# A change to a kernel

A Trainium2 kernel in raw Bass. Each change is traced through the code before it is run; then its result is given, and at the end why.

## The inputs

From the reference program:

~~~python
D_MODEL = 1024
BATCH = 1
SEQ = 256
DEPTH = 1
N_MEM = 256
GRID_W = 64
EPS = 1e-6
ATT_HEADS = 8
ATT_KV_HEADS = 2
ATT_HEAD_DIM = 64
ATT_Q_DIM = ATT_HEADS * ATT_HEAD_DIM
ATT_KV_DIM = ATT_KV_HEADS * ATT_HEAD_DIM
ATT_BLOCK = 128
ROPE_THETA = 10000.0
ROPE_PAIRS_PER_AXIS = ATT_HEAD_DIM // 4
HG_HEADS = 4
HG_HEAD_K = 128
HG_HEAD_V = 128
HG_KEY_DIM = HG_HEADS * HG_HEAD_K
HG_VAL_DIM = HG_HEADS * HG_HEAD_V
HG_CHUNK = 32
MIX_WIDTH = ATT_Q_DIM + HG_VAL_DIM
IN_SPLITS = (ATT_Q_DIM, ATT_KV_DIM, ATT_KV_DIM, HG_KEY_DIM, HG_KEY_DIM, HG_KEY_DIM, HG_VAL_DIM, HG_VAL_DIM)
N_IN = ATT_Q_DIM + 2 * ATT_KV_DIM + 3 * HG_KEY_DIM + 2 * HG_VAL_DIM
X_HEADS = 4
X_HEAD_DIM = D_MODEL // X_HEADS
D_FF = 2816
CONV_W = 3
CHUNK = 64
Q_BLOCK = 128
RMS_EPS = 1e-6
MAX_STREAM_OFFSET_CHUNKS = 512
DA_HEADS = 8
DA_HEAD_DIM = 64
DA_QK_WIDTH = DA_HEADS * 2 * DA_HEAD_DIM
DA_V_DIM = 2 * DA_HEAD_DIM
DA_V_WIDTH = DA_HEADS * DA_V_DIM
MLA_HEADS = 8
MLA_Q_RANK = 384
MLA_KV_RANK = 256
def setup_inputs(seed=0):
    out = dict(first_inputs(seed))
    for name, value in second_inputs(seed + 1).items():
        if name != "x":
            out[name + "_2"] = value
    return out
def setup_inputs(seed=0):
    import zlib
    import numpy as np
    out = dict(_drawn_inputs(seed))
    spreads = {}
    factors = {'q_norm_g': 8.0,
     'k_norm_g': 6.89,
     'conv_b': 3.45,
     'lambda_q1_2': 64.0,
     'lambda_k1_2': 5.265,
     'lambda_q2_2': 36.04,
     'lambda_k2_2': 27.048,
     'da_subln_2': 13.831,
     'q_a_norm_2': 8.0,
     'kv_a_norm_2': 4.694,
     'ln_ffn_post_2': 2.782}
    for name, (base, spread) in spreads.items():
        noise = np.random.default_rng([zlib.crc32(name.encode()), seed]).standard_normal(out[name].shape)
        drawn = base * np.exp(spread * noise) if base else spread * noise
        out[name] = jnp.asarray(drawn.astype(out[name].dtype))
    for name, factor in factors.items():
        out[name] = (out[name] * factor).astype(out[name].dtype)
    return out
~~~

## The kernel

This version passes the check below. Parts that the changes do not touch are left out, as marked.

~~~python
from contextlib import ExitStack
import numpy as np
import concourse.bass as bass
from concourse import mybir
F32 = mybir.dt.float32
F32R = mybir.dt.float32r
BF16 = mybir.dt.bfloat16
I32 = mybir.dt.int32
ALU = mybir.AluOpType
ACT = mybir.ActivationFunctionType
AX = mybir.AxisListType
P = 128
S = 256
D = 1024
KT = D // P
R = S // P
EPS = 1e-6
# ... lines 18 to 67 left out
    half = DA_DIM // 2
    t[:, C_INV:C_QROW] = np.float32(1) / np.power(
        np.float32(ROPE_THETA), np.arange(half, dtype=np.float32) * np.float32(2.0 / DA_DIM))
    for half in (0, P // 2):
# ... lines 72 to 79 left out
class Banks:
# ... lines 81 to 85 left out
    def take(self, pe, key, bank, readers=1):
# ... lines 87 to 91 left out
    def full(self, key):
        bank, use, _ = self.at[key]
        return self.filled[bank], use
    def empty_but_last(self, key):
        bank, _, done = self.at[key]
        return self.emptied[bank], done - 1
    def empty(self, key):
        bank, _, done = self.at[key]
        return self.emptied[bank], done
    def fill(self, key):
        return self.filled[self.at[key][0]]
    def release(self, key):
        return self.emptied[self.at[key][0]]
def build(nc, a, out):
    ctx = ExitStack()
    with ctx:
# ... lines 108 to 116 left out
        B, B_AT = [], []
# ... lines 118 to 126 left out
        TA, TB = (sb(n, [P, KT, 2, S], F32R) for n in ("ta", "tb"))
# ... lines 128 to 131 left out
        ROWG = sb("rowg", [P, D])
        SG = sb("sg", [P, 512])
        probs = sb("probs", [P, 4, R * S])
        probsT = sb("probsT", [P, 2, 2 * S])
        ST = sb("st", [P, 400])
        neghalf = sb("neghalf", [P, 32])
# ... lines 138 to 151 left out
        rows = v3(B[0], 0, R, D)
# ... lines 153 to 195 left out
        FF_TS = 4
        ffTs = {1: [pair(TA, 2 * g, 2) for g in range(FF_TS)], 2: [pair(TB, 2 * g, 2) for g in range(FF_TS)]}
# ... lines 198 to 206 left out
        bank = [ctx.enter_context(nc.psum_tensor(f"ps{i}", [P, 512], F32)) for i in range(8)]
        G, M = [0, 1, 2, 3], [4, 5, 6, 7]
        banks = Banks([sem(f"filled{i}") for i in range(8)], [sem(f"emptied{i}") for i in range(8)])
        stats = {}
# ... lines 211 to 220 left out
        lb_e, lb, lb_left, lb_max = stat(16), stat(8), stat(8), stat(8)
# ... lines 222 to 251 left out
        def s(name):
            if name not in named:
                named[name] = sem(name)
            return named[name]
# ... lines 256 to 427 left out
        def _(pe):
# ... lines 429 to 432 left out
            def products(o, l, r, start, stop, check=True):
                for n, (a_, b_) in enumerate(((0, 0), (0, 1), (1, 0))):
                    mm = pe.matmul(o, l[a_], r[b_], start=(start and n == 0), stop=(stop and n == 2),
                                   skip_group_check=not check)
                return mm
# ... lines 438 to 465 left out
            def gemm_rows(name, T, part=None, into=None):
# ... lines 467 to 470 left out
                for q in range(lo, end):
# ... lines 472 to 476 left out
                    for r, key in enumerate(keys):
# ... lines 478 to 486 left out
                        if q == count - 1:
                            mm.then_inc(banks.fill(key), 1)
                    piece_used(m, mm, keys[1] if q == count - 1 else None)
            def row_pass(names, T, r, held, then=()):
                then = dict(then)
                at = 0
                for name in names:
# ... lines 494 to 496 left out
                    for q in range(count):
# ... lines 498 to 515 left out
                        if q == count - 1:
                            mm.then_inc(banks.fill(key), 1)
                        if r == R - 1:
                            piece_used(m, mm, key if q == count - 1 else None)
            def xo_piece(k, r, held):
# ... lines 521 to 528 left out
                for c, key in enumerate(keys):
                    mm = products(bank[banks.at[key][0]][:, :], [t[:, k, r * P:(r + 1) * P] for t in oxT],
                                  [t[:, 0, c * 512:(c + 1) * 512] for t in w], k == 0, k == KT - 1)
                    if k == KT - 1:
                        mm.then_inc(banks.fill(key), 1)
# ... lines 534 to 540 left out
            def turn_rows(name, src, r, half, b, ready, readers):
# ... lines 542 to 547 left out
                mm.then_inc(banks.fill(key), 1)
# ... lines 549 to 561 left out
            def cols_half(name, T, half, js=(0, 1)):
                key = f"{name}.{half}"
                for j in js:
# ... lines 565 to 575 left out
                    if j == 1:
                        mm.then_inc(banks.fill(key), 1)
                    piece_used(m, mm, key if j == 1 else None)
            def turn(key, src, tiles, b, readers):
# ... lines 580 to 584 left out
                mm.then_inc(banks.fill(key), 1)
# ... lines 586 to 594 left out
            for r in range(R):
                for m in range(4):
# ... lines 597 to 602 left out
                    if r == R - 1:
                        mm.then_inc(banks.fill(f"pre_mix_g.{m}"), 1)
# ... lines 605 to 616 left out
            def level(n):
# ... lines 618 to 627 left out
                for b in range(2):
# ... lines 629 to 650 left out
                    mm.then_inc(banks.fill(key), 1)
# ... lines 652 to 678 left out
            for r in range(R):
# ... lines 680 to 688 left out
                mm.then_inc(banks.fill(key), 1)
# ... lines 690 to 698 left out
            def attend(name, units, ready, scores, values, spans, fill):
                for step in range(units + 2):
                    if step < units:
# ... lines 702 to 705 left out
                        scores(step, bank[M[step % 2]]).then_inc(banks.fill(key), 1)
                    run(*fill.get((step, "scored"), ()))
                    if 1 <= step <= units:
# ... lines 709 to 718 left out
                        mm.then_inc(banks.fill(key), 1)
                    run(*fill.get((step, "turned"), ()))
                    if step >= 2:
# ... lines 722 to 726 left out
                        mm.then_inc(banks.fill(key), 1)
                    run(*fill.get((step, "valued"), ()))
# ... lines 729 to 741 left out
            def scores1(p):
# ... lines 743 to 746 left out
                for r in range(R):
                    for i in range(2):
                        d = slice(i * ATT_DIM, (i + 1) * ATT_DIM)
                        done[i] = pe.matmul(bank[M[i]][:, r * S:(r + 1) * S], qT1[d, p, r * P:(r + 1) * P],
                                            kT1[d, p // 2, :], start=True, stop=True)
                for mm, key in zip(done, keys):
                    mm.then_inc(banks.fill(key), 1)
            def turn_probs1(p):
                for u in (2 * p, 2 * p + 1):
# ... lines 756 to 758 left out
                    for kt in range(2):
                        for r in range(R):
                            mm = pe.transpose(bank[b][:, kt * S + r * P:kt * S + (r + 1) * P],
                                              probs[:, u % 4, r * S + kt * P:r * S + (kt + 1) * P], ident)
                    mm.then_inc(banks.fill(f"att1.t{u}"), 1)
            def values1(p):
# ... lines 765 to 769 left out
                for kt in range(2):
                    for i in range(2):
                        d = slice(i * ATT_DIM, (i + 1) * ATT_DIM)
# ... lines 773 to 775 left out
                mm.then_inc(banks.fill(key), 1)
# ... lines 777 to 827 left out
            attend("attx", X_HEADS, readyx, by_rows(scoresx, (S, S)), valuesx, (S, S),
                   {(0, "scored"): [(cols_half, "w_xq1", hTx, 0, (0,))], (1, "scored"): [(cols_half, "w_xq1", hTx, 0, (1,))],
                    (1, "turned"): [(cols_half, "w_xq1", hTx, 1, (0,))], (2, "turned"): [(cols_half, "w_xq1", hTx, 1, (1,))],
                    (3, "valued"): [(xo_of, 0)], (4, "valued"): [(xo_of, 1)], (5, "valued"): [(xo_of, 2), (xo_of, 3)]})
            def ffn(f, T, second_pass, norm):
# ... lines 833 to 838 left out
                for it in range(2):
                    for r in range(R):
                        pe.wait_ge(*banks.empty(f"f{f}.in{it}.{r}"))
                    for j in range(2):
# ... lines 843 to 850 left out
                        mm.then_inc(banks.fill(key), 1)
                def up_split(i):
                    for j in range(2):
                        for c in range(2):
# ... lines 855 to 865 left out
                            mm.then_inc(banks.fill(key), 1)
                            piece_used(m, mm, key)
                def up(i):
                    if i >= SPLIT_FROM.get(f, FF_ITERS):
                        return up_split(i)
                    for j in range(2):
# ... lines 872 to 874 left out
                        for c in range(2):
                            m, w = next_piece(key)
                            for k in range(KT):
                                mm = products(o[:, c * S:(c + 1) * S], [t[:, k, :] for t in w],
                                              [t[:, k, :] for t in T], k == 0, k == KT - 1)
                            if c == 1:
                                mm.then_inc(banks.fill(key), 1)
                            piece_used(m, mm, key if c == 1 else None)
                held_down = {}
                def down_part(i, k, r, c):
                    if len(held_down[i]) == k:
                        held_down[i].append(next_piece(f"f{f}.d{i}"))
                    m, w = held_down[i][k]
                    return products(bank[M[2 * c + r]][:, :], [t[:, k, r * P:(r + 1) * P] for t in ffTs[f][i % FF_TS]],
                                    [t.rearrange("p a (c n) -> p a c n", c=2)[:, 0, c] for t in w],
                                    i == 0 and k == 0, i == FF_ITERS - 1 and k == 1, check=False)
                def down_pieces(i):
# ... lines 892 to 894 left out
                    held_down[i] = []
                    pe.wait_ge(s(f"ffn{f}_T"), i + 1)
                def down(i):
                    down_pieces(i)
                    for k in range(2):
                        for r in range(R):
                            for c in range(2):
                                mm = down_part(i, k, r, c)
                        piece_used(held_down[i][k][0], mm)
                def down_rows(i, r):
                    if r == 0:
                        down_pieces(i)
                    for k in range(2):
                        for c in range(2):
# ... lines 909 to 920 stand in the diff
                            mm = down_part(i, k, r, c)
                        mm.then_inc(banks.fill(key), 1)
                    for k in range(2):
                        used_at[held_down[i][k][0]] = banks.full(key)
                up(2)
                down(0)
                down(1)
# ... lines 928 to 937 left out
                last_down(0)
                down_rows(8, 1)
                down_rows(9, 1)
                return last_down
            last_down = ffn(1, hTf1, lambda then: xo_pass(1, held, then), "pre_ffn_g")
            def turn_second(r, half, b):
                return lambda: turn_sums("ln_mix_pre_2", "ffn1_added", r, half, b)
            last_down(1, {(0, 1): turn_second(0, 0, M[0]), (1, 0): turn_second(0, 1, M[2])})
# ... lines 946 to 980 left out
            def scores_da(h):
# ... lines 982 to 984 left out
                for r, n in enumerate((P, S)):
                    for i in range(2):
                        d = slice(i * DA_DIM, (i + 1) * DA_DIM)
                        pe.matmul(bank[M[i]][:, r * S:r * S + n], qaT[d, h, r * P:(r + 1) * P], kaT[d, h, 0:n],
                                  start=(r == 0), stop=False, skip_group_check=True)
                for i, key in enumerate(keys):
                    masked(bank[M[i]], i * DA_DIM, (i + 1) * DA_DIM).then_inc(banks.fill(key), 1)
            def turn_probs_da(h):
# ... lines 993 to 995 left out
                for r in range(R):
                    for kt in range(r + 1):
                        mm = pe.transpose(bank[M[2]][:, kt * S + r * P:kt * S + (r + 1) * P],
                                          probs[:, (2 * h + 1) % 4, r * S + kt * P:r * S + (kt + 1) * P], ident)
                mm.then_inc(banks.fill(key), 1)
            def values_da(h):
# ... lines 1002 to 1009 left out
                mm.then_inc(banks.fill(key), 1)
            def uq_nope(c, half):
# ... lines 1012 to 1017 left out
                for j in range(2):
                    o = bank[banks.at[key][0]][:, j * S:(j + 1) * S]
                    for i in range(Q_RANK // P):
                        mm = products(o, [t[:, i, j] for t in w], [t[:, i, :] for t in cqT],
                                      i == 0, i == Q_RANK // P - 1)
                mm.then_inc(banks.fill(key), 1)
# ... lines 1024 to 1028 left out
            def uq_rope(c, r):
# ... lines 1030 to 1036 left out
                for i in range(Q_RANK // P):
                    mm = products(o, [t[:, i, r * P:(r + 1) * P] for t in cqT],
                                  [t[:, i].rearrange("p h d -> p (h d)") for t in w], i == 0, i == Q_RANK // P - 1)
                mm.then_inc(banks.fill(key), 1)
                if r == 1:
                    piece_used(m, mm, key)
            def ukv_k(i):
                m, w = next_piece("ukv")
                for b in range(2):
                    key = f"ukv.{2 * i + b}"
                    banks.take(pe, key, next_g())
                    for j in range(2):
                        o = bank[banks.at[key][0]][:, j * S:(j + 1) * S]
                        for k in range(2):
                            mm = products(o, [t[:, k, 2 * b + j] for t in w], [t[:, k, :] for t in ckvT],
                                          k == 0, k == 1)
                    mm.then_inc(banks.fill(key), 1)
                piece_used(m, mm, key)
            def ukv_v(c):
                m, w = next_piece("ukv")
                for r in range(R):
                    key = f"ukv.v{c}{r}"
                    banks.take(pe, key, next_g())
                    for k in range(2):
                        mm = products(bank[banks.at[key][0]][:, :], [t[:, k, r * P:(r + 1) * P] for t in ckvT],
                                      [t[:, k].rearrange("p h d -> p (h d)") for t in w], k == 0, k == 1)
                    mm.then_inc(banks.fill(key), 1)
# ... lines 1064 to 1102 left out
            def scores_mla(p):
# ... lines 1104 to 1106 left out
                for r, n in enumerate((P, S)):
                    q = slice(r * P, (r + 1) * P)
# ... lines 1109 to 1111 left out
                for r, n in enumerate((P, S)):
                    q = slice(r * P, (r + 1) * P)
                    for i in range(2):
                        d = slice(i * MLA_ROPE, (i + 1) * MLA_ROPE)
                        pe.matmul(bank[M[i]][:, r * S:r * S + n], qrT[d, p, q], krT[d, 0:n],
                                  start=False, stop=False, skip_group_check=True)
                for i, key in enumerate(keys):
                    masked(bank[M[i]], i * MLA_ROPE, (i + 1) * MLA_ROPE).then_inc(banks.fill(key), 1)
            def turn_probs_mla(p):
                for u in (2 * p, 2 * p + 1):
# ... lines 1122 to 1124 left out
                    for r in range(R):
                        for kt in range(r + 1):
                            mm = pe.transpose(bank[b][:, kt * S + r * P:kt * S + (r + 1) * P],
                                              probs[:, u % 4, r * S + kt * P:r * S + (kt + 1) * P], ident)
                    mm.then_inc(banks.fill(f"mla.t{u}"), 1)
            def values_mla(p):
# ... lines 1131 to 1142 left out
                mm.then_inc(banks.fill(key), 1)
# ... lines 1144 to 1164 left out
            values_mla(3)
            for p in range(MLA_HEADS // 2):
                operand(2 * p, f"mla.o{p}")
            merge, leave = ("w_proj_b_20", "w_proj_b_21"), ("w_o_20", "w_o_21")
            held = []
            row_pass(merge, obT, 0, held)
            row_pass(merge, obT, 1, held, {2: lambda: turn_merged(0, 0, M[0]), 3: lambda: turn_merged(0, 1, M[1])})
# ... lines 1172 to 1178 stand in the diff
                for j, (_, loads) in enumerate(chunks[index[name]][1]):
                    for before in raw_before[name, j]:
                        sp.wait_ge(*lo_done(last_of[before]))
                    for dst, w in loads:
                        first = 0
                        if name == chunks[0][0] and j == 0:
                            first = P
                            sp.dma_start(dst[:, :, 0:first], w[:, 0:first].rearrange("(k p) n -> p k n", p=P)
                                         ).then_inc(s("first_piece_in"), 16)
                        sp.dma_start(dst[:, :, first:], w[:, first:].rearrange("(k p) n -> p k n", p=P)
                                     ).then_inc(raw_sem[name, j], 16)
            def row_gain(name, before=None):
                if before is not None:
                    sp.wait_ge(s(before), 4)
                sp.dma_start(ROWG[:, :], a[name].partition_broadcast(P)).then_inc(s("rowg"), 16)
# ... lines 1194 to 1202 left out
            for r in range(R):
                sp.dma_start(x[:, r, :], a["x"][r * P:(r + 1) * P, :]).then_inc(s(f"x_in{r}"), 16)
            load_all(names[:SLOTS])
            sp.dma_start(mem, a["mem"].rearrange("(r p) n -> p r n", p=P)).then_inc(s("mem_in"), 16)
            sp.dma_start(masks[:, :, :], a["masks"].rearrange("p (l n) -> p l n", n=BLOCK)).then_inc(s("masks_in"), 16)
            load_all(names[SLOTS:])
# ... lines 1209 to 1217 stand in the diff
            def step(ins):
                done[0] += 1
                ins.then_inc(s("pool_step"), 1)
                pool.wait_ge(s("pool_step"), done[0])
            def rstd(name, waits, ms, dim, r_out):
                for w in waits:
                    pool.wait_ge(*w)
                step(pool.tensor_scalar(ms, ms, 1.0 / dim, EPS, ALU.mult, ALU.add))
                pool.tensor_tensor(r_out, ms, neghalf[:, 0:ms.shape[1]], ALU.pow).then_inc(s(f"{name}_rstd"), 1)
            def rstd_of(name):
                rstd(name, [(s(f"{name}_sq"), R)], stats[name][0], DIM[name], stats[name][1])
            def rstd_post(name):
                pool.wait_ge(s(f"{name}_sq"), 4)
                m = stats[name][0]
                step(pool.tensor_tensor(m[:, 0:2], m[:, 0:2], m[:, 2:4], ALU.add))
                rstd(name, [], m[:, 0:2], D, stats[name][1])
            def rstd_rows(name, r):
                m, o = stats[name]
                m, more, o = m[:, r:r + 1], m[:, R + r:R + r + 1], o[:, r:r + 1]
                pool.wait_ge(s(f"{name}_sq"), 2 * r + 1)
                step(pool.tensor_scalar(m, m, 1.0 / D, EPS, ALU.mult, ALU.add))
                pool.wait_ge(s(f"{name}_sq"), 2 * (r + 1))
                step(pool.tensor_scalar(m, more, 1.0 / D, m, ALU.mult, ALU.add))
                pool.tensor_tensor(o, m, neghalf[:, 0:1], ALU.pow).then_inc(s(f"{name}_rstd"), 1)
            step(pool.memset(neghalf[:, :], -0.5))
            for r in range(R):
                sums, rstds = (t[:, r:r + 1] for t in stats["pre_mix_g"])
                rstd("pre_mix_g", [(s("pre_mix_g_sq"), r + 1)], sums, D, rstds)
# ... lines 1246 to 1259 left out
            for r in range(R):
# ... lines 1261 to 1263 left out
                for a_, b_ in ((0, 1), (1, 0)):
                    pool.tensor_tensor(zp[:, :, a_], zp[:, :, a_], tp[:, :, b_], ALU.add).then_inc(s("rope1_added"), 1)
# ... lines 1266 to 1268 left out
            for r in range(R):
                rstd_rows("w_xo", r)
                rstd_rows("pre_ffn_g", r)
            for name in ("ffn1", "ln_mix_pre_2"):
                for r in range(R):
                    rstd_rows(name, r)
            def rstd_oa(part):
                at = part * R * DA_HEADS // 2
                q = slice(at, at + R * DA_HEADS // 2)
                rstd("oa", [(s("oa_sq"), (part + 1) * R * DA_HEADS // 2)], stats["oa"][0][:, q], P,
                     stats["oa"][1][:, q])
            for n, name in enumerate(ROPE2_ORDER):
                if name == ("kr", 0, 0):
                    rstd("cq", [(s("cq_sq"), 2)], stats["cq"][0], Q_RANK, stats["cq"][1])
                    rstd("ckv", [(s("ckv_sq"), 2)], stats["ckv"][0], KV_RANK, stats["ckv"][1])
# ... lines 1284 to 1290 left out
                pool.tensor_tensor(o[:, :, 0], o[:, :, 0], t[:, :, 1], ALU.add).then_inc(s("rope2"), 1)
                pool.tensor_tensor(o[:, :, 1], o[:, :, 1], t[:, :, 0], ALU.add).then_inc(s("rope2"), 1)
# ... lines 1293 to 1297 left out
            for r in range(R):
                for c in range(2):
                    pool.wait_ge(*banks.empty(f"w_proj_a_2{c}.{r}"))
                    pool.wait_ge(s("gates"), 2 * r + 1)
                    q = slice(c * 512, (c + 1) * 512)
                    pool.tensor_tensor(merged[:, r, q], y_a[:, r, q], siga[:, r, q], ALU.mult
                                       ).then_inc(s("y_a_gated"), 1)
# ... lines 1305 to 1312 stand in the diff
            hi_at = [0]
            lent_after = {("w_proj_b_20", 3): banks.full(f"da.o{DA_HEADS - 1}"),
                          ("w_proj_b_21", 4): banks.full(f"mla.s{MLA_HEADS - 1}"),
                          ("w_proj_b_21", 5): banks.full(f"mla.s{MLA_HEADS - 1}"),
                          ("w_proj_b_21", 8): banks.full(f"mla.s{MLA_HEADS - 1}"),
                          ("w_proj_b_21", 6): banks.full(f"mla.o{MLA_HEADS // 2 - 1}"),
# ... lines 1319 to 1335 left out
            def pre_norm(name, src, waits, T, gain, between, added=None, before=None):
                if added:
                    before()
                for r in range(R):
                    if not added:
                        for w in waits[r]:
                            act.wait_ge(*w)
                        act.activation(rows[:, r, :], src[:, r, :], ACT.Square,
                                       accum_out=stats[name][0][:, r:r + 1]).then_inc(s(f"{name}_sq"), 1)
                    else:
                        for c in range(2):
                            act.wait_ge(s(added), 2 * r + c + 1)
                            q = slice(c * 512, (c + 1) * 512)
                            act.activation(rows[:, r, q], src[:, r, q], ACT.Square,
                                           accum_out=stats[name][0][:, 2 * c + r:2 * c + r + 1]
# ... lines 1351 to 1378 left out
            act.activation(lb_e, lb_e, ACT.Exp).then_inc(s("lb_exp"), 1)
# ... lines 1380 to 1426 left out
            for r in range(R):
                act.wait_ge(*banks.empty(f"aq.{r}"))
                act.wait_ge(*banks.empty(f"akv.{r}"))
                act.activation(rtmp[:, r * 640:(r + 1) * 640], qkv[:, r, 0:640], ACT.Square).then_inc(s("qk1_squares"), 1)
# ... lines 1431 to 1437 left out
            for half in range(2):
                for b in range(2):
                    act.wait_ge(*banks.empty(f"level6.{b}"))
                block = slice(half * BLOCK, (half + 1) * BLOCK)
# ... lines 1442 to 1444 left out
            for b in range(2):
                key = f"level7.{b}"
                act.wait_ge(*banks.full(key))
                for half in range(2):
                    block, other = (slice(i * BLOCK, (i + 1) * BLOCK) for i in (half, 1 - half))
# ... lines 1450 to 1459 left out
            for r in range(R):
                act.wait_ge(*banks.full(f"rec.{r}"))
                act.activation(recsq[:, r, :], bank[banks.at[f"rec.{r}"][0]][:, :], ACT.Square).then_inc(s("rec_squares"), 1)
            ahead(reached["level8"] + 2)
            def square_oa(h):
                act.wait_ge(*banks.empty(f"da.o{h}"))
                for r in range(R):
                    at = h // 4 * 8 + r * 4 + h % 4
                    act.activation(oa_square[:, r * P:(r + 1) * P], oa[:, r, h * P:(h + 1) * P], ACT.Square,
                                   accum_out=stats["oa"][0][:, at:at + 1]).then_inc(s("oa_sq"), 1)
            def attend(name, units, spans, fill):
                for step in range(units + 1):
                    if step < units:
# ... lines 1473 to 1478 left out
                        for r in range(R):
                            act.activation(probs[:, u % 4, r * S:r * S + spans[r]],
                                           bank[b][:, r * S:r * S + spans[r]], ACT.Exp,
                                           bias=smax[name][:, R * u + r:R * u + r + 1],
                                           accum_out=ssum[name][:, R * u + r:R * u + r + 1]
# ... lines 1484 to 1497 left out
                    for f, *args in fill.get(step, ()):
# ... lines 1499 to 1508 left out
            def exp1(p):
                for u in (2 * p, 2 * p + 1):
# ... lines 1511 to 1513 left out
                    for r in range(R):
                        act.activation(probs[:, u % 4, r * S:(r + 1) * S], bank[M[u % 2]][:, r * S:(r + 1) * S], ACT.Exp,
                                       bias=smax["att1"][:, R * u + r:R * u + r + 1],
                                       accum_out=ssum["att1"][:, R * u + r:R * u + r + 1]
# ... lines 1518 to 1531 left out
            def post(name, keys, first=0):
                for i, key in enumerate(keys, first):
                    act.wait_ge(*banks.full(key))
                    act.activation(rows[:, i % 2, (i // 2) * 512:(i // 2 + 1) * 512],
                                   bank[banks.at[key][0]][:, :], ACT.Square,
                                   accum_out=stats[name][0][:, i:i + 1]).then_inc(s(f"{name}_sq"), 1)
# ... lines 1538 to 1687 left out
            def rstd2(r):
                return stats["ln_mix_pre_2"][1][:, r:r + 1]
            ahead_of("ckvr", 1)
            for name, n in (("cq", Q_RANK), ("ckv", KV_RANK)):
                ahead_of("ckvr" if name == "cq" else "ka0", 3)
                for r in range(R):
# ... lines 1694 to 1697 left out
                    act.activation(lat_sq[:, at:at + n], bank[banks.at[key][0]][:, 0:n], ACT.Square,
                                   scale=rstd2(r), accum_out=stats[name][0][:, r:r + 1]).then_inc(s(f"{name}_sq"), 1)
# ... lines 1700 to 1734 left out
            def exp_da(h):
                if h >= 2:
                    act.wait_ge(*banks.full(f"da.t{h - 2}"))
                for u in (2 * h, 2 * h + 1):
                    act.wait_ge(s("da_max"), R * (u + 1))
                    for r, n in enumerate((P, S)):
                        act.activation(probs[:, u % 4, r * S:r * S + n], bank[M[u % 2]][:, r * S:r * S + n], ACT.Exp,
                                       bias=smax["da"][:, R * u + r:R * u + r + 1],
                                       accum_out=ssum["da"][:, R * u + r:R * u + r + 1]
# ... lines 1744 to 1781 left out
            def exp_mla(p):
                for u in (2 * p, 2 * p + 1):
# ... lines 1784 to 1786 left out
                    for r, n in enumerate((P, S)):
                        act.activation(probs[:, u % 4, r * S:r * S + n], bank[M[u % 2]][:, r * S:r * S + n], ACT.Exp,
                                       bias=smax["mla"][:, R * u + r:R * u + r + 1],
                                       accum_out=ssum["mla"][:, R * u + r:R * u + r + 1]
# ... lines 1791 to 1822 left out
            def gate_silu(i, g):
                key = f"f2.g{i}"
                if i >= 2:
                    for c in range(2):
                        act.wait_ge(*banks.empty(f"{key}.{c}"))
                    act.activation(ffe[g], ffe[g], ACT.Silu).then_inc(s("ffn2_silu"), 1)
                    return
                act.wait_ge(*banks.full(key))
# ... lines 1831 to 1838 stand in the diff
            def mark(ins):
                done[0] += 1
                ins.then_inc(s("dve_step"), 1)
            def own():
                dve.wait_ge(s("dve_step"), done[0])
            def step(ins):
                mark(ins)
                own()
# ... lines 1847 to 1859 left out
            def pre_norm(name, src, T, gain, before, between):
                before()
                for r in range(1 if name == "pre_x_g" else R):
                    dve.wait_ge(s(f"{name}_rstd"), r + 1 if name == "pre_mix_g" else 1)
                    for c in range(2):
                        q = slice(c * 512, (c + 1) * 512)
                        dve.tensor_scalar(rows[:, r, q], src[:, r, q], stats[name][1][:, r:r + 1], None, ALU.mult
# ... lines 1867 to 1890 left out
            dve.memset(probs[:, 0, :], 0.0).then_inc(s("blank"), 1)
            dve.wait_ge(s("col_in"), 16)
            raw = COL[:, COL_LB:COL_LB + 16].rearrange("p (d l h) -> p d l h", d=2, l=2)
            e = lb_e.rearrange("p (d l h) -> p d l h", d=2, l=2)
# ... lines 1895 to 1910 left out
            step(dve.tensor_scalar(ang[:, 2], ang[:, 3], 1.0 / (2 * PI), ROUND, ALU.mult, ALU.add))
# ... lines 1912 to 1914 left out
            for part in (TURN1, TURN2, TURN3):
                step(dve.scalar_tensor_tensor(full, turns, -part, full, ALU.mult, ALU.add))
            dve.tensor_scalar(ang[:, 0], ang[:, 3], 3.1415925, -3.1415925, ALU.min, ALU.max).then_inc(s("angles"), 1)
            step(dve.tensor_scalar(ang[:, 1], ang[:, 3], PI / 2, None, ALU.add))
            step(dve.tensor_scalar(ang[:, 2], ang[:, 1], PI, -2 * PI, ALU.is_gt, ALU.mult))
            step(dve.tensor_tensor(ang[:, 1], ang[:, 1], ang[:, 2], ALU.add))
# ... lines 1921 to 1926 left out
            dve.tensor_reduce(lam_dot, lamv[:, 0:4:2, :], AX.X, ALU.add).then_inc(s("lam_dots"), 1)
            ahead_of("hfb", 3)
            dve.wait_ge(s("lb_exp"), 1)
            step(dve.tensor_tensor(lb_max.rearrange(two, d=2), e[:, :, 0], e[:, :, 1], ALU.add))
            step(dve.reciprocal(lb_max, lb_max))
            step(dve.tensor_tensor(lb.rearrange(two, d=2), e[:, :, 0], lb_max.rearrange(two, d=2), ALU.mult))
            step(dve.tensor_scalar(lb_left, lb, -1.0, 1.0, ALU.mult, ALU.add))
            def forget(name, d):
                for half in range(2):
                    t = FD[:, d * NS + half * 512:d * NS + (half + 1) * 512]
                    dve.wait_ge(*banks.empty(f"h{name}.{half}"))
                    for j in range(2):
                        c = 4 * d + 2 * half + j
                        f = dve.tensor_scalar(t[:, j * S:(j + 1) * S], t[:, j * S:(j + 1) * S],
                                              lb_left[:, c:c + 1], lb[:, c:c + 1], ALU.mult, ALU.add)
# ... lines 1942 to 1950 left out
            dve.tensor_tensor(kdiag, KD[:, 0:NS], KD[:, NS:2 * NS], ALU.add).then_inc(s("kdiag"), 1)
            ahead_of("hq", 5)
            def keep_level(n):
                for b in range(2):
                    key = f"level{n}.{b}"
                    if n == LEVELS:
# ... lines 1957 to 1959 left out
                        continue
# ... lines 1961 to 1963 left out
                    else:
                        dve.wait_ge(*banks.empty(f"level{n - 1}.{b}"))
                        dve.copy_predicated(Ablock[:, 4 * b:4 * b + 4, :],
                                            masks[:, n - 1:n, :].bitcast(I32).to_broadcast([P, 4, BLOCK]),
# ... lines 1968 to 2015 left out
            for r in range(R):
                dve.wait_ge(s("qk1_squares"), r + 1)
                dve.tensor_reduce(stats["qk1"][0][:, r * 10:(r + 1) * 10],
                                  rtmp[:, r * 640:(r + 1) * 640].rearrange("p (h d) -> p h d", d=64),
                                  AX.X, ALU.add).then_inc(s("qk1_sq"), 1)
            def heads(t):
                return t.rearrange("p (h d) -> p h d", d=64)
            def table(t, n):
                return t.unsqueeze(1).to_broadcast([P, n, 64])
# ... lines 2025 to 2032 left out
            def rope1_scale(r):
# ... lines 2034 to 2037 left out
                dve.tensor_tensor(heads(z[:, 0:512]), heads(z[:, 0:512]),
                                  f[:, 0:8].unsqueeze(2).to_broadcast([P, 8, 64]), ALU.mult).then_inc(s("rope1"), 1)
# ... lines 2040 to 2062 left out
            for r in range(R):
                dve.wait_ge(s("rec_squares"), r + 1)
                dve.tensor_reduce(stats["rec"][0][:, r * 4:(r + 1) * 4],
                                  recsq[:, r, :].rearrange("p (h d) -> p h d", d=P), AX.X,
                                  ALU.add).then_inc(s("rec_sq"), 1)
# ... lines 2068 to 2134 left out
            def residual(name, keys, loads, between):
                dve.wait_ge(s("rowg"), 16 * loads)
                for i, key in enumerate(keys):
# ... lines 2138 to 2140 left out
                    dve.tensor_tensor(rows[:, r, q], psum(key), ROWG[:, q], ALU.mult).then_inc(banks.release(key), 1)
                between()
                dve.wait_ge(s(f"{name}_rstd"), 1)
                for r in range(R):
                    for c in range(2):
                        dve.wait_ge(*banks.empty(keys[2 * c + r]))
                        q = slice(c * 512, (c + 1) * 512)
                        dve.scalar_tensor_tensor(x[:, r, q], rows[:, r, q], stats[name][1][:, r:r + 1], x[:, r, q],
                                                 ALU.mult, ALU.add).then_inc(s(f"{name}_added"), 1)
# ... lines 2150 to 2159 left out
            def scaled(name, key, c, r, loads):
                dve.wait_ge(s("rowg"), 16 * loads)
                dve.wait_ge(s(f"{name}_sq"), 2 * r + c + 1)
                q = slice(c * 512, (c + 1) * 512)
                dve.tensor_tensor(rows[:, r, q], psum(key), ROWG[:, q], ALU.mult).then_inc(banks.release(key), 1)
            def added_rows(name, keys, r):
                dve.wait_ge(s(f"{name}_rstd"), r + 1)
                for c in range(2):
                    dve.wait_ge(*banks.empty(keys[c]))
                    q = slice(c * 512, (c + 1) * 512)
                    dve.scalar_tensor_tensor(x[:, r, q], rows[:, r, q], stats[name][1][:, r:r + 1], x[:, r, q],
                                             ALU.mult, ALU.add).then_inc(s(f"{name}_added"), 1)
# ... lines 2172 to 2210 left out
            def add_halves(f, i, j, dst):
                for c in range(2):
# ... lines 2213 to 2220 left out
                    dve.tensor_tensor(dst[c], o[:, 0:S], dst[c], ALU.add).then_inc(banks.release(key), 1)
            def ffn_out(f, i, g, val, waits, prod_sem, made):
# ... lines 2223 to 2225 left out
                if i >= FF_TS:
                    dve.wait_ge(*used_at[pieces_of[f"f{f}.d{i - FF_TS}"][-1]])
# ... lines 2228 to 2341 left out
            for name, dst, n in (("cq", cq, Q_RANK), ("ckv", ckv, KV_RANK)):
                if name == "ckv":
                    ahead_of("ka0", 3)
                for r in range(R):
# ... lines 2346 to 2351 left out
                    dve.tensor_scalar(dst[:, r, :], z[:, 0:n], stats[name][1][:, r:r + 1], rstd2(r),
# ... lines 2353 to 2392 left out
            def probs_da(h):
# ... lines 2394 to 2400 left out
                p0, p1 = ([probs[:, (u + i) % 4, r * S:r * S + n] for r, n in enumerate((P, S))] for i in range(2))
# ... lines 2402 to 2404 left out
                for r in range(R):
                    i = dve.scalar_tensor_tensor(p1[r], p1[r], d1[:, r:r + 1], p0[r], ALU.mult, ALU.add)
                i.then_inc(s("da_probs"), 1)
            def normalise_oa(part):
                dve.wait_ge(s("oa_rstd"), part + 1)
                f = stats["oa"][1][:, 8 * part:8 * part + 8]
                step(dve.tensor_scalar(f, f, 1.0 - LAMBDA_INIT, None, ALU.mult))
                for r in range(R):
                    g = oa[:, r, part * 4 * P:(part + 1) * 4 * P].rearrange("p (h d) -> p h d", d=P)
                    dve.tensor_tensor(g, g, f[:, r * 4:(r + 1) * 4].unsqueeze(2).to_broadcast([P, 4, P]),
# ... lines 2415 to 2446 left out
            def probs_mla(p):
                for u in (2 * p, 2 * p + 1):
# ... lines 2449 to 2451 left out
                    for r, n in enumerate((P, S)):
                        t = probs[:, u % 4, r * S:r * S + n]
# ... lines 2454 to 2483 left out
            def merge_rows(c, r):
                q = slice(c * 512, (c + 1) * 512)
# ... lines 2486 to 2491 left out
                dve.tensor_tensor(m, m, sigb[:, r, q], ALU.add).then_inc(s("merged"), 1)
# ... lines 2493 to 2515 left out
            def silu_up(i, g):
                key = f"f2.v{i}"
                if i >= 2:
                    add_halves(2, i, 1, by_tile(ffprod[g]))
                    ffn_out(2, i, g, ffprod[g], [banks.empty(f"{key}.{c}") for c in range(2)] + [(s("ffn2_silu"), i - 1)],
                            s("ffn2_prod"), (s("ffn2_prod"), i - 1))
                    return
# ... lines 2523 to 2532 stand in the diff
    "w_down", "post_ffn_g", "positions_2", "ln_mix_pre_2", "w_in_2", "lambda_q1_2", "lambda_k1_2",
    "lambda_q2_2", "lambda_k2_2", "da_subln_2", "q_a_norm_2", "w_uq_2", "kv_a_norm_2", "w_ukv_2",
    "w_proj_a_2", "w_proj_b_2", "w_o_2", "ln_mix_post_2", "ln_ffn_pre_2", "w_ffn_gate_2", "w_ffn_up_2",
    "w_ffn_down_2", "ln_ffn_post_2",
]
def kernel(**inputs):
# ... lines 2539 to 2552 left out
    out = nc.dram_tensor("out_x", (S, D), F32, kind="ExternalOutput").ap()
    build(nc, aps, out)
    result = run_bass_kernel_spmd(nc, [{"in_" + n: v for n, v in arrays.items()}], core_ids=[0])
    return result.results[0]["out_x"].reshape(1, S, D)
~~~

## The check

Each version is built for the chip and then run in the instruction-level simulator with its race detector on. The run must end, and the outputs must be finite and agree with the reference within bounds. A version can fail by a data race, a semaphore race, a deadlock, NaN or inf, wrong values, a read of memory that it has not written, or a refusal by the build. The simulator fills memory that was never written with NaN and refuses most reads of bytes that still belong to an earlier tile.

## Change 1, to the kernel above

~~~diff
--- before.py
+++ after.py
@@ -909,12 +909,23 @@
                             mm = down_part(i, k, r, c)
                         if r == R - 1:
                             piece_used(held_down[i][k][0], mm)
-                def last_down(r, turned={}):
+                def last_down(r, turned={}, halved=False):
                     i = FF_ITERS - 1
                     if r == 0:
                         down_pieces(i)
                     for c in range(2):
                         key = f"ffn{f}.{2 * c + r}"
+                        if halved and c == 1:
+                            for half in range(2):
+                                n = slice(half * S, (half + 1) * S)
+                                for k in range(2):
+                                    w = held_down[i][k][1]
+                                    mm = products(bank[M[2 * c + r]][:, n],
+                                                  [t[:, k, r * P:(r + 1) * P] for t in ffTs[f][i % FF_TS]],
+                                                  [t.rearrange("p a (c n) -> p a c n", c=2)[:, 0, c, n] for t in w],
+                                                  False, k == 1, check=False)
+                                mm.then_inc(banks.fill(key) if half else s("last_half"), 1)
+                            continue
                         for k in range(2):
                             if (c, k) in turned:
                                 turned[c, k]()
@@ -1172,7 +1183,7 @@
             held = []
             row_pass(leave, mergedT, 0, held, {2: lambda: turn_merged(1, 0, M[2]), 3: lambda: turn_merged(1, 1, M[3])})
             last_down = ffn(2, hTf2, lambda then: row_pass(leave, mergedT, 1, held, then), "ln_ffn_pre_2")
-            last_down(1)
+            last_down(1, halved=True)
         @block.sync
         def _(sp):
             def load(name):
@@ -1209,9 +1220,10 @@
             o = out.rearrange("(r p) n -> p r n", p=P)
             for r in range(R):
                 for c in range(2):
+                    n = 512 if r + c < 2 else S
                     sp.wait_ge(s("ffn2_added"), 2 * r + c + 1)
-                    sp.dma_start(o[:, r, c * 512:(c + 1) * 512], x[:, r, c * 512:(c + 1) * 512]).then_inc(s("stored"), 16)
-            sp.wait_ge(s("stored"), 16 * 4)
+                    sp.dma_start(o[:, r, c * 512:c * 512 + n], x[:, r, c * 512:c * 512 + n]).then_inc(s("stored"), 16)
+            sp.wait_ge(s("stored"), 16 * 5)
         @block.gpsimd
         def _(pool):
             done = [0]
@@ -1305,8 +1317,14 @@
             for r in range(R):
                 rstd_rows("w_o_2", r)
                 rstd_rows("ln_ffn_pre_2", r)
-            for r in range(R):
-                rstd_rows("ffn2", r)
+            rstd_rows("ffn2", 0)
+            last_mean, last_rstd = stats["ffn2"][0][:, 3:4], stats["ffn2"][1][:, 1:2]
+            pool.wait_ge(s("last_mean"), 1)
+            pool.tensor_tensor(last_rstd, last_mean, neghalf[:, 0:1], ALU.pow).then_inc(s("ffn2_rstd"), 1)
+            pool.wait_ge(s("ffn2_rstd"), 2)
+            q = slice(768, 1024)
+            step(pool.tensor_tensor(rows[:, 1, q], rows[:, 1, q], last_rstd.to_broadcast([P, S]), ALU.mult))
+            pool.tensor_tensor(x[:, 1, q], rows[:, 1, q], x[:, 1, q], ALU.add).then_inc(s("last_added"), 1)
         @block.scalar
         def _(act):
             act.dma_start(ident_col[:, :], a["ident_col"]).then_inc(s("col_in"), 16)
@@ -1831,8 +1849,15 @@
                 act.activation(ffe[g], bank[banks.at[key][0]][:, :], ACT.Silu).then_inc(banks.release(key), 1)
             ffn(2, gate_silu, lambda i, g: None, lambda i, g: None)
             for r in range(R):
-                for c in range(2):
+                for c in range(2 - r):
                     post_rows_of("ffn2", f"ffn2.{2 * c + r}", c, r)
+            for half in range(2):
+                act.wait_ge(*(banks.full("ffn2.3") if half else (s("last_half"), 1)))
+                q = slice(half * S, (half + 1) * S)
+                act.activation(probs[:, 3, q], bank[M[3]][:, q], ACT.Square, accum_out=lb_e[:, half:half + 1]
+                               ).then_inc(s("last_sq"), 1)
+            act.wait_ge(s("last_added"), 1)
+            act.dma_start(out[P:2 * P, 768:1024], x[:, 1, 768:1024]).then_inc(s("stored"), 16)
         @block.vector
         def _(dve):
             done = [0]
@@ -2523,10 +2548,29 @@
                 ffn_out(2, i, g, bank[banks.at[key][0]][:, :], [banks.empty(f"f2.g{i}"), banks.full(key)],
                         banks.release(key), banks.empty(key))
             ffn(2, gate_halves, lambda i, g: None, silu_up)
-            for r in range(R):
-                for c in range(2):
-                    scaled("ffn2", f"ffn2.{2 * c + r}", c, r, 5)
-                added_rows("ffn2", (f"ffn2.{r}", f"ffn2.{2 + r}"), r)
+            for c in range(2):
+                scaled("ffn2", f"ffn2.{2 * c}", c, 0, 5)
+            added_rows("ffn2", ("ffn2.0", "ffn2.2"), 0)
+            scaled("ffn2", "ffn2.1", 0, 1, 5)
+            sums, rstds = stats["ffn2"]
+            for half in range(2):
+                dve.wait_ge(*(banks.full("ffn2.3") if half else (s("last_half"), 1)))
+                q = slice(512 + half * S, 512 + (half + 1) * S)
+                dve.tensor_tensor(rows[:, 1, q], bank[M[3]][:, half * S:(half + 1) * S], ROWG[:, q], ALU.mult
+                                  ).then_inc(s("last_scaled") if half == 0 else banks.release("ffn2.3"), 1)
+                dve.wait_ge(s("last_sq"), half + 1)
+                if half == 0:
+                    step(dve.tensor_tensor(sums[:, 1:2], sums[:, 1:2], lb_e[:, 0:1], ALU.add))
+                    step(dve.tensor_scalar(sums[:, 1:2], sums[:, 1:2], 1.0 / D, EPS, ALU.mult, ALU.add))
+                else:
+                    dve.tensor_scalar(sums[:, 3:4], lb_e[:, 1:2], 1.0 / D, sums[:, 1:2], ALU.mult, ALU.add
+                                      ).then_inc(s("last_mean"), 1)
+            dve.wait_ge(s("ffn2_rstd"), 2)
+            dve.wait_ge(*banks.empty("ffn2.1"))
+            dve.wait_ge(s("last_scaled"), 1)
+            for q in (slice(0, 512), slice(512, 768)):
+                dve.scalar_tensor_tensor(x[:, 1, q], rows[:, 1, q], rstds[:, 1:2], x[:, 1, q],
+                                         ALU.mult, ALU.add).then_inc(s("ffn2_added"), 1)
 INPUTS = [
     "x", "mem", "pre_mix_g", "w_in", "q_norm_g", "k_norm_g", "hg_lb", "hg_out_norm_g", "w_out", "pre_x_g",
     "post_mix_g", "mem_norm_g", "w_xq", "w_xkv", "w_xo", "post_x_g", "pre_ffn_g", "w_up", "conv_w", "conv_b",
~~~

### Trace

1. The hunks in order.
 - PE `last_down`: new `halved` path for `c == 1`. It writes `bank[M[2 * c + r]]` in column halves 0:256 and 256:512, with increments on `s("last_half")` and then `banks.fill(key)`.
 - PE call site: `last_down(1, halved=True)` for ffn 2.
 - SP: the store of r=1, c=1 shrinks to columns 512:768, and the final wait becomes 16*5 on `stored`.
 - Pool: `rstd_rows("ffn2", 1)` is replaced by a pow on `stats["ffn2"]` column 3, a scale of `rows[:, 1, 768:1024]` and an add into `x`; it touches `last_mean`, `ffn2_rstd`, `last_added`.
 - ACT: one `post_rows_of` is dropped. Two half-bank Squares go into `probs[:, 3]` with sums in `lb_e`, incrementing `last_sq`; then comes a DMA of the last quarter.
 - DVE: `scaled` for ffn2.3 is replaced by two half-bank multiplies plus the mean arithmetic; the final adds cover 0:512 and 512:768.

2. PE indices. `last_down(0)` runs inside `ffn` with `halved` False, so `down_part` has filled `held_down[i]`. With r=1, c=0 gives key ffn2.1 by the old path. With c=1 the key is ffn2.3 and the bank is M[3], index 7. The weight view `[:, 0, c, n]` is 256 columns wide, matching output `[:, n]`. Both k values run for half 0, then both for half 1; `start` is False, so each half adds to sums from earlier iterations. Each column still gets both k terms of the last iteration. After the loop `key` is still ffn2.3, so `used_at` is valid. The arithmetic closes.

3. Store counts. SP waits on `ffn2_added` 1, 2, 3, 4. DVE gives 2 from `added_rows(..., 0)` and 2 from the final loop, the third for columns 0:512 and the fourth for 512:768. SP's n is 512, 512, 512, 256. `stored` receives 4*16 from SP and 16 from ACT, or 80 = 16*5. The wait needs every increment, so no subset can meet it.

4. Statistics. `ffn2_sq` gets 3 increments, for r=0 twice and r=1, c=0 once. `scaled("ffn2", "ffn2.1", 0, 1, 5)` waits for 2*1+0+1 = 3. By the pattern in `rstd_rows`, the c=0, r=1 sum is column 1. DVE waits `last_sq` 1 and adds `lb_e[:, 0:1]` into column 1 under `step`, then scales by 1/D and adds EPS under `step`. Half 1 waits `last_sq` 2 and forms column 3 as `lb_e[:, 1:2]`/D plus column 1. This is the full mean plus EPS, counted once. Pool raises it to -0.5, taking `ffn2_rstd` from 1 to 2. No wrong value appears.

5. Does Pool read `rows[:, 1, 768:1024]` before DVE wrote it? The half-1 multiply increments `banks.release("ffn2.3")`, which Pool does not await. Pool waits `last_mean`, carried by a later DVE instruction. The Trainium skill calls VectorE strict FIFO and says the next operation does not start until the pipe empties, while warning that this is not a data-visibility fence for an unsynchronised same-engine read. Here the consumer waits for a completion increment of a later instruction, itself behind the `last_sq` wait. The passing `probs_da` also increments only on the last of its two writes. The suspicion remains weak and is not a finding.

6. Pool's own chain: `pool.wait_ge(s("ffn2_rstd"), 2)` covers its own pow result, and `step` covers the in-place scale before the add. Its operands are all SBUF. DVE writes `x[:, 1, 0:768]` and Pool writes 768:1024, which are disjoint. ACT's DMA follows `last_added`. DVE's final adds wait `ffn2_rstd` 2, the release of ffn2.1, and `last_scaled` for 512:768. These close.

7. New scratch. `probs[:, 3, 0:512]` is within the declared [P, 4, 512]; its last printed use is unit 7 of mla, whose transposes precede the ffn on PE. `lb_e` is 16 wide and its printed uses are at the start. Any alias would be in left-out lines. Both are written before they are read.

8. Bank 7 between PE and its readers. After half 0, PE's last matmul increments `last_half` and PE goes straight on to half 1:
 `mm.then_inc(banks.fill(key) if half else s("last_half"), 1)`
 No wait stands between the halves. PE then issues 2 k values times 3 products, six matmuls into `bank[M[3]][:, 256:512]`.
 On `last_half` = 1, ACT starts `act.activation(probs[:, 3, q], bank[M[3]][:, q], ACT.Square, ...)` on 0:256, and DVE starts `dve.tensor_tensor(rows[:, 1, q], bank[M[3]][:, half * S:(half + 1) * S], ...)`.
 Could any other wait hold the readers until half 1 ends? ACT's only wait for half 0 is `(s("last_half"), 1)`. DVE's is the same, with `banks.full("ffn2.3")` used only when `half` is 1. So PE writes bank 7 while ACT and DVE may read it, on all 128 partitions. The columns are disjoint, but the bank is the same.
 The Trainium skill's PSUM page states that two engines on one bank and quadrant at once collide, disjoint columns included, and that the hardware neither arbitrates nor stalls. Splitting the columns therefore gives no protection.

9. Bank 7 between ACT and DVE. The old `scaled` held DVE with `dve.wait_ge(s(f"{name}_sq"), 2 * r + c + 1)` before its PSUM read, so ACT's Square was done first. In the new loop `dve.wait_ge(s("last_sq"), half + 1)` comes after the multiply. For half 0 both engines start from `last_half`; for half 1 both start from `banks.full("ffn2.3")`. The two reads of one bank are unordered in both trips. The same page counts reads against reads as collisions.

10. Does the passing code keep to whole banks elsewhere? `up` increments fill only at `c == 1`, `uq_nope` only after both j, and the pre_mix_g loop only at `r == R - 1`. Each printed fill comes after the whole bank is written. The new code departs from that hand-over.

11. Weighing. Semaphore counts, indices, values and operand legality close, and no cycle of waits is seen: PE depends on no new semaphore, ACT issues both `last_sq` increments before it waits for `last_added`, and DVE issues `last_mean` before it waits for `ffn2_rstd` 2. The fault met first is step 8, PE filling half 1 of bank 7 while half 0 is being read; six matmuls follow `last_half` at once, so overlap is practically certain. Step 9 adds an unordered pair of readers on that bank. The forecast is a PSUM bank conflict reported as a data race. The remaining doubt is whether the detector judges by bank or only by bytes.

Verdict before the run: it fails with a data race (chance of passing: 12 in 100).

### Result

The version failed with a data race.

~~~text
PsumBankConflict: PSUM bank conflict (core 0): Activation READ(ps7) and the earlier PE WRITE(ps7) both use PSUM bank 7, partitions 0-31, and nothing orders them: the earlier instruction is PE instruction #4782 and engine Activation is only synchronized with PE instructions through #4776.
Prior Instruction I-5942 :  PE Matmult out=[dt.float32@ps7_set+256:[[512, 128], [1, 256]]] in=[dt.float32r@lent2hi_59_set+768:[[1024, 128], [1, 256]], dt.float32r@sb_tb_set+2944:[[4096, 128], [1, 128]]] start_tensor_calc=False stop_tensor_calc=True tile_size=(128, 128) tile_position=(0, 0)  update:S[filled7]++1
Current Instruction I-8225 : ACT Activation wait:S[last_half]>=1 out=[dt.float32@sb_probs_set+1536:[[2048, 128], [1, 256]], dt.float32@sb_st_set+302:[[400, 128], [1, 1]]] in=[dt.float32@ps7_set:[[512, 128], [1, 256]], 0, 1, 0] func=ActivationFunctionType.Square  update:S[last_sq]++1
~~~

## Trying a fix

Steps 8 and 9 found this. Activation's READ of ps7, released by last_half, meets PE instruction #4782, the half-1 WRITE at ps7+256; Activation is synchronized only through PE #4776. Step 9's unordered ACT and DVE reads need mending too: concurrent work requires another bank, and the bank 7 readers an order.

~~~diff
--- before.py
+++ after.py
@@ -917,13 +917,18 @@
                         key = f"ffn{f}.{2 * c + r}"
                         if halved and c == 1:
-                            for half in range(2):
+                            for half, k in ((1, 0), (0, 0), (0, 1), (1, 1)):
                                 n = slice(half * S, (half + 1) * S)
-                                for k in range(2):
-                                    w = held_down[i][k][1]
-                                    mm = products(bank[M[2 * c + r]][:, n],
-                                                  [t[:, k, r * P:(r + 1) * P] for t in ffTs[f][i % FF_TS]],
-                                                  [t.rearrange("p a (c n) -> p a c n", c=2)[:, 0, c, n] for t in w],
-                                                  False, k == 1, check=False)
-                                mm.then_inc(banks.fill(key) if half else s("last_half"), 1)
+                                o = bank[M[2 * c + r]][:, n]
+                                apart = half == 1 and k == 1
+                                if apart:
+                                    key = f"ffn{f}.last"
+                                    banks.take(pe, key, next_g())
+                                    o = bank[banks.at[key][0]][:, 0:S]
+                                w = held_down[i][k][1]
+                                mm = products(o, [t[:, k, r * P:(r + 1) * P] for t in ffTs[f][i % FF_TS]],
+                                              [t.rearrange("p a (c n) -> p a c n", c=2)[:, 0, c, n] for t in w],
+                                              apart, k == 1 or half == 1, check=False)
+                                if k == 1:
+                                    mm.then_inc(banks.fill(key), 1)
                             continue
                         for k in range(2):
@@ -1853,7 +1858,8 @@
                     post_rows_of("ffn2", f"ffn2.{2 * c + r}", c, r)
             for half in range(2):
-                act.wait_ge(*(banks.full("ffn2.3") if half else (s("last_half"), 1)))
+                act.wait_ge(*(banks.empty("ffn2.last") if half else banks.full("ffn2.3")))
                 q = slice(half * S, (half + 1) * S)
-                act.activation(probs[:, 3, q], bank[M[3]][:, q], ACT.Square, accum_out=lb_e[:, half:half + 1]
+                src = rows[:, 1, 768:1024] if half else bank[M[3]][:, q]
+                act.activation(probs[:, 3, q], src, ACT.Square, accum_out=lb_e[:, half:half + 1]
                                ).then_inc(s("last_sq"), 1)
             act.wait_ge(s("last_added"), 1)
@@ -2555,13 +2561,21 @@
             sums, rstds = stats["ffn2"]
             for half in range(2):
-                dve.wait_ge(*(banks.full("ffn2.3") if half else (s("last_half"), 1)))
                 q = slice(512 + half * S, 512 + (half + 1) * S)
-                dve.tensor_tensor(rows[:, 1, q], bank[M[3]][:, half * S:(half + 1) * S], ROWG[:, q], ALU.mult
-                                  ).then_inc(s("last_scaled") if half == 0 else banks.release("ffn2.3"), 1)
-                dve.wait_ge(s("last_sq"), half + 1)
                 if half == 0:
+                    dve.wait_ge(*banks.full("ffn2.3"))
+                    dve.wait_ge(s("last_sq"), 1)
+                    dve.tensor_tensor(rows[:, 1, q], bank[M[3]][:, 0:S], ROWG[:, q], ALU.mult
+                                      ).then_inc(s("last_scaled"), 1)
+                    dve.tensor_copy(rows[:, 1, 768:1024], bank[M[3]][:, S:2 * S]
+                                    ).then_inc(banks.release("ffn2.3"), 1)
                     step(dve.tensor_tensor(sums[:, 1:2], sums[:, 1:2], lb_e[:, 0:1], ALU.add))
                     step(dve.tensor_scalar(sums[:, 1:2], sums[:, 1:2], 1.0 / D, EPS, ALU.mult, ALU.add))
                 else:
+                    dve.wait_ge(*banks.empty("ffn2.3"))
+                    dve.wait_ge(*banks.full("ffn2.last"))
+                    dve.tensor_tensor(rows[:, 1, q], rows[:, 1, q], bank[banks.at["ffn2.last"][0]][:, 0:S],
+                                      ALU.add).then_inc(banks.release("ffn2.last"), 1)
+                    dve.wait_ge(s("last_sq"), 2)
+                    step(dve.tensor_tensor(rows[:, 1, q], rows[:, 1, q], ROWG[:, q], ALU.mult))
                     dve.tensor_scalar(sums[:, 3:4], lb_e[:, 1:2], 1.0 / D, sums[:, 1:2], ALU.mult, ALU.add
                                       ).then_inc(s("last_mean"), 1)
~~~

All bank 7 writes now precede its fill, ACT reads it before DVE, and the remaining half-1 term fills a separately taken bank. DVE combines both parts before ACT squares them, and steps the last multiply before last_mean. The new risks are the left-out bodies of take and next_g, an alias of rows or probs, and the release counts. The printed uses support all of these, so passing is likelier than not. Chance of passing: 77 in 100.

The patched version failed with a data race.

~~~text
RaceCondition: Single-core race (core 0)
WRITE(sb_probs) without proper synchronization with prior op WRITE(sb_probs) which is Activation instruction #739, but this WRITE is only synchronized with Activation instructions through #736.
Prior Instruction I-8224 : ACT Activation wait:S[filled5]>=42 out=[dt.float32@sb_probs_set+1536:[[2048, 128], [1, 512]], dt.float32@sb_st_set+57:[[400, 128], [1, 1]]] in=[dt.float32@ps5_set:[[512, 128], [1, 512]], 0, 1, 0] func=ActivationFunctionType.Square  update:S[ffn2_sq]++1
Current Instruction I-8226 : ACT Activation wait:S[filled7]>=34 out=[dt.float32@sb_probs_set+1536:[[2048, 128], [1, 256]], dt.float32@sb_st_set+302:[[400, 128], [1, 1]]] in=[dt.float32@ps7_set:[[512, 128], [1, 256]], 0, 1, 0] func=ActivationFunctionType.Square  update:S[last_sq]++1
~~~

### A second try, on top of the first

The bank conflict is gone; step 7's scratch shows a fault it had hidden, which the first try left in place. Activation #739, I-8224, reads ps5, so it is the Square of ffn2.1; it writes 512 columns at sb_probs+1536, which is probs[:, 3], since each slot has 512 columns. I-8226, the change's half-0 Square, writes 256 columns there after waiting only for filled7, and is synchronized with Activation only through #736. For the detector, queue order alone does not order the two writes. I-8224 increments ffn2_sq, which receives exactly three increments, from the ffn2 calls of post_rows_of. The repair makes Activation wait for the third before either half writes probs. A wait before the loop covers both halves and any of the three slots, and it needs no other scratch.

~~~diff
--- before.py
+++ after.py
@@ -1857,4 +1857,5 @@
                 for c in range(2 - r):
                     post_rows_of("ffn2", f"ffn2.{2 * c + r}", c, r)
+            act.wait_ge(s("ffn2_sq"), 3)
             for half in range(2):
                 act.wait_ge(*(banks.empty("ffn2.last") if half else banks.full("ffn2.3")))
~~~

The wait for three ffn2_sq increments orders I-8224 before both new Squares. All three come from Activation instructions already issued, so it adds no cycle, and no fourth increment exists to race. The two halves write disjoint columns and separate lb_e columns. What remains is whether the later DVE combination, the Pool tail or a left-out alias hides another fault; their printed waits look complete, which favours a pass. Chance of passing: 83 in 100.

The patched version passed the check.

The pass confirms that the wait on `ffn2_sq` removes the reported race and that nothing else trips the check; the patched version was not run on a chip. Both faults are cured. Three half-1 products still follow the fill of ffn2.3, but they go to the bank taken for `ffn2.last`, and DVE's bank 7 reads wait for ACT's Square. That this is a bank other than 7 rests on the list `G` and on the left-out body of `next_g`. No printed line reads the squares in `probs[:, 3]`, so the printed code shows no value that the second race would spoil; the wait on `ffn2_sq` meets the check's demand for an order. The first try's sentence "The printed uses support all of these" is false for `probs`, which the Square of ffn2.1 also writes. "any of the three slots" guesses at the left-out body of `post_rows_of`, and the count of three increments rests on it too, although the message shows one of them and the wait in `scaled` for ffn2.1 asks for three. The stepped last multiply was never tested alone.

## Why change 1 failed

The message and the Trainium skill's page on PSUM set the unit: a bank by 32-partition quadrant, whichever columns are touched. Before the change one increment on `banks.fill(key)` followed every matmul of ffn2.3, and the wait on `ffn2_sq` in `scaled` put DVE's read behind ACT's Square.

The second run adds a rule: the detector does not let ACT's queue order stand for completion, so an ACT write to SBUF bytes that an earlier ACT instruction wrote must be ordered after that instruction's completion. The accumulating matmuls of PE, which write one PSUM region again and again with no wait between them, pass the check.

The PSUM overlap would harm a chip: by the same page it is not arbitrated, raises `PSUM_COLLISION`, and gives colliding readers mostly wrong data.

The trace in hindsight. The forecast was right, and step 8 decided it, including the count of six matmuls. Step 10 is false in saying "Each printed fill comes after the whole bank is written": the printed loops of `turn_probs_da` and `turn_probs_mla` write only columns 0 to 255 and 384 to 511 before their fill, because `kt` runs over `range(r + 1)`. The hand-over that matters is an increment on the last write to the bank. Its narrower examples hold for `up` and `uq_nope`.

Step 7 looked only at printed uses of `probs`; the second run showed that the Square of ffn2.1, behind the left-out body of `post_rows_of`, writes the same slot. Step 4 rested partly on a pattern for the column of the r=1 sum. The first result settles step 11's doubt: the detector judges by bank. Step 9's pair was not reported; the patched version orders it. Step 5's suspicion was never tested alone either; the patched version waits for that multiply before `last_mean`.

To carry over. When a change hands part of a PSUM bank to a reader early, check whether the producer still writes any other column of that bank in the same 32-partition quadrants, and whether readers on two engines are ordered there; disjoint columns do not separate engines. Then check that SBUF scratch which ACT writes again is ordered after its last writer's completion, even when that writer is an earlier instruction in the same queue.
